# Hybrid transformer block with FFNs, gated delta scan and attention stages

A Trainium2 kernel in Tile, and a series of changes to it. Each change is traced through the code, then its result is given.

The kernel runs an FFN, a mixing stage, a second FFN and a second attention stage over 528 and then 512 token columns, with features on the partitions. The matmuls with fed weights are done in three passes over operands split into high and low parts; weight pieces pass through `feed` and `fed` in order. `bank()` hands out the eight PSUM banks by rotating over a group string, and a bank is free again once its tile has been read. The normalisation sums for the two FFNs and the mixing stage are kept in `accq`, turned into a rate per token by `token_rsqrt`, and spread over all partitions by `rows` into `R` or `R2`. Dependencies recorded on every tile give the semaphore waits between TensorE, VectorE, ScalarE, GpSimd and the DMA queues.

## The inputs

The reference program's inputs, by name, type and shape:

~~~text
x: float32 [1, 512, 1024]
meta_tokens: float32 [16, 1024]
ffn1_norm: float32 [1, 1024]
ffn1_w_gate: float32 [1, 1024, 2816]
ffn1_w_up: float32 [1, 1024, 2816]
ffn1_w_down: float32 [1, 2816, 1024]
mix_norm: float32 [1, 1024]
w_in: float32 [1, 1024, 4528]
q_norm: float32 [1, 256]
w_uq: float32 [1, 256, 768]
kv_norm: float32 [1, 128]
w_ukv: float32 [1, 128, 1024]
w_mla_o: float32 [1, 512, 1024]
conv_w: float32 [1, 4, 1536]
a_log: float32 [1, 8]
dt_bias: float32 [1, 8]
gdn_norm: float32 [1, 64]
w_gdn_o: float32 [1, 512, 1024]
w_out: float32 [1, 1024, 1024]
ffn2_norm: float32 [1, 1024]
ffn2_w_gate: float32 [1, 1024, 2816]
ffn2_w_up: float32 [1, 1024, 2816]
ffn2_w_down: float32 [1, 2816, 1024]
final_norm: float32 [1024]
c_2: float32 [1, 1024]
w_ada_2: float32 [1, 1024, 3072]
b_ada_2: float32 [1, 3072]
norm_gain_2: float32 [1, 1024]
w_in_2: float32 [1, 1024, 3096]
b_nsa_gate_2: float32 [1, 24]
q_gain_a_2: float32 [1, 64]
k_gain_a_2: float32 [1, 64]
sinks_2: float32 [1, 8]
q_gain_b_2: float32 [1, 64]
k_gain_cmp_2: float32 [1, 64]
k_gain_sel_2: float32 [1, 64]
k_gain_win_2: float32 [1, 64]
cmp_pos_k_2: float32 [1, 32, 64]
cmp_pos_v_2: float32 [1, 32, 64]
w_cmp_k1_2: float32 [1, 2048, 256]
w_cmp_k2_2: float32 [1, 256, 64]
w_cmp_v1_2: float32 [1, 2048, 256]
w_cmp_v2_2: float32 [1, 256, 64]
w_out_2: float32 [1, 1024, 1024]
rel_bias_2: float32 [32, 16]
~~~

## The kernel

This version passes the check below. Parts that the changes do not touch are left out, as marked.

~~~python
import math
from contextlib import ExitStack
from itertools import chain
import numpy as np
import concourse.bass as bass
import concourse.tile as tile
from concourse import mybir
F32 = mybir.dt.float32
F32R = mybir.dt.float32r
U8 = mybir.dt.uint8
AF = mybir.ActivationFunctionType
ALU = mybir.AluOpType
AX = mybir.AxisListType
PSUM = bass.MemoryType.PSUM
DRAM = bass.MemoryType.DRAM
NM = 16
S = 512
NT = S + NM
D = 1024
KD = 8
FF = 2816
KF = FF // 128
HF = KF // 2
EPS = 1e-6
BIG = 1e30
XB = [(NM + 128 * i, 128) for i in range(4)]
MB = (0, NM)
HALVES = [(0, 264), (264, 264)]
FULL = [(0, 512)]
BA_C, Q_C, K_C, V_C, CQ_C, CKV_C, Z_C, GM_C, GG_C = "ba", "q", "k", "v", "cq", "ckv", "z", "gm", "gg"
WIN_ORDER = ["k0", "k1", "k2", "k3", "q0", "q1", "q2", "q3", "v0", "v1", "v2", "v3", "cq0", "cq1", "ckv", "ba",
             "z0", "z1", "z2", "z3"] + [f"gm{i}" for i in range(8)] + [f"gg{i}" for i in range(8)]
def _cols(w, m):
    k = w.shape[0] // 128
    n = w.shape[1] // 128
    return np.ascontiguousarray(w.reshape(k, 128, n, 128).transpose(2, 1, 0, 3))
def _vec(v):
    return np.ascontiguousarray(v.reshape(-1, 128).T)
class Pack:
    def __init__(self):
        self.parts, self.at, self.n = [], {}, 0
    def add(self, name, a):
        a = np.asarray(a, np.float32).reshape(128, -1)
        self.at[name] = (self.n, a.shape[1])
        self.parts.append(a)
        self.n += a.shape[1]
    def get(self):
        return np.ascontiguousarray(np.concatenate(self.parts, 1))
def _t5_bucket(n):
    n = np.maximum(n, 0)
    nf = np.maximum(n, 1).astype(np.float32)
    large = 16 + (np.log(nf / np.float32(16)) / np.float32(math.log(8.0)) * np.float32(16)).astype(np.int32)
    return np.where(n < 16, n, np.minimum(large, 31))
# ... lines 54 to 169 left out
def weave(main, side=(), rate=1.0):
    side, due = iter(side), 0.0
    for _ in main:
        due += rate
        while due >= 1:
            next(side, None)
            due -= 1
    for _ in side:
        pass
def body(tc, A, out, VAT, CAT, tap=lambda name, ap: None):
    nc = tc.nc
    V, SC, G, T, SY = nc.vector, nc.scalar, nc.gpsimd, nc.tensor, nc.sync
    es = ExitStack()
    def pool(name, bufs=1, side="left", st=es, **k):
        return st.enter_context(tc.tile_pool(name=name, bufs=bufs, side=side, **k))
    def scope():
        st = ExitStack()
        es.callback(st.close)
        return st
# ... lines 189 to 192 left out
    big = pool("big")
    sm = pool("small", 3)
    def col(t, at, n, j=None):
        o, w = at[n]
        return t[:, o:o + w] if j is None else t[:, o + j:o + j + 1]
    cst = const.tile([128, A["cst0"].shape[1]], F32, name="cst")
    vec = const.tile([128, A["vec"].shape[1]], F32, name="vec")
    C = lambda n: col(cst, CAT, n)
    W = lambda n, j=None: col(vec, VAT, n, j)
# ... lines 202 to 204 left out
    hT = hp.tile([128, KD, NT], F32, name="hT")
    SY.dma_start(out=vec, in_=A["vec"])
    for k in range(KD):
        SY.dma_start(out=hT[:, k], in_=A["xT"][:, k])
    SC.dma_start(out=cst, in_=A["cst0"])
    turn = {}
    ALL = "01234567"
    def bank(group=ALL):
        i = turn.get(group, 0)
        turn[group] = i + 1
        b = group[i % len(group)]
        return psum.tile([128, 512], F32, tag="b" + b, name="b" + b)
    feed, fed = [], []
    def split_weights(src, shape):
        n = int(np.prod(shape[1:]))
        raw = wp.tile([128, 1024], F32, tag="wraw", name="wraw", bufs=4)
        hi = wp.tile([128, 1024], F32R, tag="whi", name="whi", bufs=2)
        lo = wp.tile([128, 1024], F32R, tag="wlo", name="wlo", bufs=2)
        if len(shape) == 3:
            v3 = lambda t: t[:, :n].rearrange("p (a b) -> p a b", a=shape[1])
        else:
            v3 = lambda t: t[:, :n]
        SY.dma_start(out=v3(raw), in_=src)
        SC.activation(hi[:, :n], raw[:, :n], AF.Copy)
        V.tensor_sub(lo[:, :n], raw[:, :n], hi[:, :n].bitcast(F32))
        return v3(hi), v3(lo)
    AHEAD = 1
    def next_w():
        while feed and len(fed) <= AHEAD:
            fed.append(split_weights(*feed.pop(0)))
        return fed.pop(0)
    def feed_block(src, K):
        for o in range(0, K, 8):
            n = min(8, K - o)
            feed.append((src[:, o:o + n], (128, n, 128)))
    def split_x(hi, lo, src, scale=None):
        if scale is None:
            SC.activation(hi, src, AF.Copy)
            V.tensor_sub(lo, src, hi.bitcast(F32))
        else:
            SC.activation(hi, src, AF.Copy, scale=scale)
            V.scalar_tensor_tensor(lo, src, scale, hi.bitcast(F32), op0=ALU.mult, op1=ALU.subtract)
    def mm3(ps, wh, wl, xh, xl, start, stop):
        T.matmul(ps, lhsT=wh, rhs=xh, start=start, stop=False)
        T.matmul(ps, lhsT=wh, rhs=xl, start=False, stop=False)
        T.matmul(ps, lhsT=wl, rhs=xh, start=False, stop=stop)
    def mm_steps(banks, K, xh, xl, halves):
        k = 0
        while k < K:
            wh, wl = next_w()
            n = wh.shape[1]
            for kk in range(n):
                c = k + kk
                for b, (o, m) in zip(banks, halves):
                    T.matmul(b[:, :m], lhsT=wh[:, kk], rhs=xh[:, c, o:o + m], start=c == 0, stop=False)
                for b, (o, m) in zip(banks, halves):
                    T.matmul(b[:, :m], lhsT=wh[:, kk], rhs=xl[:, c, o:o + m], start=False, stop=False)
                for b, (o, m) in zip(banks, halves):
                    T.matmul(b[:, :m], lhsT=wl[:, kk], rhs=xh[:, c, o:o + m], start=False, stop=c == K - 1)
                if kk % 2:
                    yield
            k += n
    def mm_block(*args):
        for _ in mm_steps(*args):
            pass
    def rpow(dst, src):
        G.tensor_tensor(out=dst, in0=src, in1=C("mhalf")[0:src.shape[0], 0:src.shape[1]], op=ALU.pow)
    def token_rsqrt(acc, blocks, nfeat, name, grp=ALL):
        p = bank(grp)
        for j, (o, n) in enumerate(blocks):
            T.matmul(p[:n, j:j + 1], lhsT=acc[:, o:o + n], rhs=ones[:, 0:1], start=True, stop=True)
        nb = len(blocks)
        v = sm.tile([128, 8], F32, tag="tv", name="tv")
        r = sm.tile([128, 8], F32, tag=name, name=name, bufs=1)
        if nb > 4:
            V.memset(v[:, 4:5], 1.0)
            V.tensor_scalar(v[:NM, 4:5], p[:NM, 4:5], 1.0 / nfeat, EPS, op0=ALU.mult, op1=ALU.add)
        V.tensor_scalar(v[:, 0:4], p[:, 0:4], 1.0 / nfeat, EPS, op0=ALU.mult, op1=ALU.add)
        rpow(r[:, :nb], v[:, :nb])
        return r
    def rows(dst, r, meta, grp=ALL):
        dg = sm.tile([128, 4, 128], F32, tag="diag", name="diag", bufs=1)
        V.tensor_tensor(out=dg, in0=ident.unsqueeze(1).to_broadcast([128, 4, 128]),
                        in1=r[:, 0:4].unsqueeze(2).to_broadcast([128, 4, 128]), op=ALU.mult)
        p = bank(grp)
        T.matmul(p, lhsT=ones, rhs=dg.rearrange("p a b -> p (a b)"), start=True, stop=True)
        o = NM if meta else 0
        SC.activation(dst[:, o:o + S], p, AF.Copy)
        if meta:
            d2 = sm.tile([NM, NM], F32, tag="diag2", name="diag2", bufs=1)
            V.tensor_scalar(d2, ident[:NM, :NM], r[:NM, 4:5], None, op0=ALU.mult)
            p2 = bank(grp)
            T.matmul(p2[:, :NM], lhsT=ones[:NM, :], rhs=d2, start=True, stop=True)
            SC.activation(dst[:, 0:NM], p2[:, :NM], AF.Copy)
    def add_square(acc, src, first, tp):
        if first:
            SC.activation(acc, src, AF.Square)
        else:
            q = tp.tile([128, src.shape[1]], F32, tag="sq", name="sq", bufs=2)
            SC.activation(q, src, AF.Square)
            V.tensor_add(acc, acc, q)
    def feed_ffn(n):
        for hf in range(2):
            for m in range(HF):
                for q in range(2):
                    feed_block(A["wgu" + n][hf * HF + m, q], KD)
            for m in range(KD):
                feed_block(A["wdn" + n][m, :, hf * HF:(hf + 1) * HF], HF)
    feed_ffn("1")
    for i in range(len(WIN_ORDER)):
        feed_block(A["win"][i], KD)
    def ffn(h, n_tok, o0, halves, R, xh, xl, done, step=None):
        with ExitStack() as st:
            gp = pool("ffn_g", st=st)
            tp = pool("ffn_t", 2, st=st)
            gh = gp.tile([128, HF, n_tok], F32R, name="gh")
            gl = gp.tile([128, HF, n_tok], F32R, name="gl")
            for hf in range(2):
                for m in range(HF):
                    pg = [bank() for _ in halves]
                    mm_block(pg, KD, xh, xl, halves)
                    pu = [bank() for _ in halves]
                    mm_block(pu, KD, xh, xl, halves)
                    g = tp.tile([128, n_tok], F32, tag="g", name="g")
                    u = tp.tile([128, n_tok], F32, tag="u", name="u")
                    t = tp.tile([128, n_tok], F32, tag="t", name="t")
                    for b, (o, w) in zip(pg, halves):
                        V.tensor_mul(g[:, o:o + w], b[:, :w], R[:, o:o + w])
                    SC.activation(t, g, AF.Tanh, scale=0.5)
                    for b, (o, w) in zip(pu, halves):
                        V.tensor_mul(u[:, o:o + w], b[:, :w], R[:, o:o + w])
                    V.scalar_tensor_tensor(g, t, 1.0, g, op0=ALU.add, op1=ALU.mult)
                    V.tensor_mul(u, u, g)
                    split_x(gh[:, m], gl[:, m], u)
                    if step:
                        step()
                for m in range(KD):
                    pd = [bank() for _ in halves]
                    mm_block(pd, HF, gh, gl, halves)
                    for b, (o, w) in zip(pd, halves):
                        hs = h[:, m, o0 + o:o0 + o + w]
                        V.scalar_tensor_tensor(hs, b[:, :w], 0.25, hs, op0=ALU.mult, op1=ALU.add)
                    if hf == 1:
                        done(m, tp)
    R = big.tile([128, NT], F32, name="R")
    accq = big.tile([128, NT], F32, name="accq")
    xst = scope()
    xp = pool("xg", side="right", st=xst)
    xh = xp.tile([128, KD, NT], F32R, name="xh")
    xl = xp.tile([128, KD, NT], F32R, name="xl")
    for k in range(KD):
        split_x(xh[:, k], xl[:, k], hT[:, k], W("ffn1_norm", k))
    for k in range(KD):
        add_square(accq, hT[:, k], k == 0, sm)
    rows(R, token_rsqrt(accq, XB + [MB], D, "r1"), True)
    def next1(m, tp):
        add_square(accq, hT[:, m], m == 0, tp)
    ffn(hT, NT, 0, HALVES, R, xh, xl, next1)
    R2 = big.tile([128, NT], F32, name="R2")
    hD = dram.tile([128, KD, S], F32, name="hD")
    for m in range(KD):
        split_x(xh[:, m], xl[:, m], hT[:, m], W("mix_norm", m))
        SY.dma_start(out=hD[:, m], in_=hT[:, m, NM:])
    rows(R2, token_rsqrt(accq, XB + [MB], D, "r2"), True)
    tap("h1", hT)
    if tap("stop1", None):
        return es.close()
    hst.close()
    bD = dram.tile([16, 128 * 384], F32, name="bD")
    with ExitStack() as st:
        tp = pool("bias", 1, st=st)
        c5 = tp.tile([128, A["cst3"].shape[1]], F32, name="c5", bufs=1)
        SC.dma_start(out=c5, in_=A["cst3"])
        rel = tp.tile([32, 16], F32, name="rel", bufs=1)
        SC.dma_start(out=rel, in_=A["rel"])
        bv = tp.tile([16, 768], F32, name="bv", bufs=1)
        for a in range(2):
            p = bank()
            T.matmul(p[:16, 0:384], lhsT=rel, rhs=col(c5, CAT, "t5")[:32, a * 384:a * 384 + 384], start=True, stop=True)
            V.tensor_add(bv[:, a * 384:a * 384 + 384], p[:16, 0:384], col(c5, CAT, "t5m")[:16, a * 384:a * 384 + 384])
        for a in range(2):
            SC.dma_start(out=bD[8 * a:8 * a + 8].rearrange("h (r c) -> h r c", r=128),
                         in_=bv[8 * a:8 * a + 8, a * 384:a * 384 + 384].unsqueeze(1).to_broadcast([8, 128, 384]))
    feed.append((A["wmv"], (128, 512)))
    for hp in range(4):
        feed.append((A["wml"][hp], (128, 640)))
    for w in ("wgo", "wmo"):
        for m in range(KD):
            feed_block(A[w][m], 4)
    for m in range(KD):
        feed_block(A["wo"][m], KD)
    feed_ffn("2")
    gst, mst, s2st, ost = scope(), scope(), scope(), scope()
    kp = pool("mixed", st=gst)
    zs = kp.tile([128, 4, S], F32, name="zs")
    og = kp.tile([128, 4, S], F32, name="og")
    thD = dram.tile([128, 16, S], F32, name="thD")
    kp = pool("keep", st=mst)
    qh = kp.tile([128, 2, S], F32R, name="qh")
    ql = kp.tile([128, 2, S], F32R, name="ql")
    ch = kp.tile([128, NT], F32R, name="ch")
    cl = kp.tile([128, NT], F32R, name="cl")
    krope = kp.tile([128, NT], F32, name="krope")
    cm = kp.tile([128, A["cst2"].shape[1]], F32, name="cm")
    SC.dma_start(out=cm, in_=A["cst2"])
    CM = lambda n: col(cm, CAT, n)
    s2p = pool("s2", st=s2st)
    s2 = s2p.tile([128, 12, NT], F32, name="s2")
    msk = s2p.tile([128, 7, 2, 128], U8, name="msk")
    ba = s2p.tile([16, NT], F32, name="ba")
    gtp = pool("gate_t", 2, side="right", st=ost)
    cq = gtp.tile([128, 2, S], F32, name="cq", bufs=1)
    ckv = gtp.tile([128, NT], F32, name="ckv", bufs=1)
    def win(name, banks, tp, cin):
        key = name.rstrip("0123456789")
        j = int(name[len(key):] or 0)
        halves = HALVES if key in ("q", "k", "v", "ba", "ckv") else [(NM, S)]
        pp = [bank(banks) for _ in halves]
        yield from mm_steps(pp, KD, xh, xl, halves)
        if key in ("q", "k", "v"):
            i = {"q": 0, "k": 4, "v": 8}[key] + j
            for p, (o, w) in zip(pp, HALVES):
                V.tensor_mul(cin[:, 3 + o:3 + o + w], p[:, :w], R2[:, o:o + w])
            y = tp.tile([128, NT], F32, tag="cy", name="cy")
            V.tensor_scalar(y, cin[:, 0:NT], W("conv", 4 * i), None, op0=ALU.mult)
            for tpn in range(1, 4):
                V.scalar_tensor_tensor(y, cin[:, tpn:tpn + NT], W("conv", 4 * i + tpn), y, op0=ALU.mult, op1=ALU.add)
            t = tp.tile([128, NT], F32, tag="ct", name="ct")
            SC.activation(t, y, AF.Tanh, scale=0.5)
            V.scalar_tensor_tensor(s2[:, i], t, 1.0, y, op0=ALU.add, op1=ALU.mult)
        elif key == "ba":
            for p, (o, w) in zip(pp, HALVES):
                V.tensor_mul(ba[:, o:o + w], p[0:16, :w], R2[0:16, o:o + w])
                V.tensor_mul(krope[64:128, o:o + w], p[64:128, :w], R2[64:128, o:o + w])
        elif key == "ckv":
            for p, (o, w) in zip(pp, HALVES):
                V.tensor_mul(ckv[:, o:o + w], p[:, :w], R2[:, o:o + w])
        elif key == "cq":
            V.tensor_mul(cq[:, j], pp[0], R2[:, NM:])
        elif key == "z":
            zr = gtp.tile([128, S], F32, tag="gr", name="zr", bufs=3)
            V.tensor_mul(zr, pp[0], R2[:, NM:])
            t = gtp.tile([128, S], F32, tag="gt", name="zt")
            SC.activation(t, zr, AF.Tanh, scale=0.5)
            V.scalar_tensor_tensor(zs[:, j], t, 1.0, zr, op0=ALU.add, op1=ALU.mult)
            G.tensor_scalar(zs[:, j], zs[:, j], W("gdn_norm", 0), 0.5, op0=ALU.mult, op1=ALU.mult)
        else:
            gr = gtp.tile([128, S], F32, tag="gr", name="gr", bufs=3)
            V.tensor_mul(gr, pp[0], R2[:, NM:])
            SC.activation(gr, gr, AF.Tanh, scale=0.5)
            SY.dma_start(out=thD[:, j + (8 if key == "gg" else 0)], in_=gr)
    N_FIRST = 16
    with ExitStack() as st:
        tp = pool("conv_t", 2, side="right", st=st)
        cins = [tp.tile([128, NT + 3], F32, name=f"cin{i}", bufs=1) for i in range(3)]
        for c in cins:
            V.memset(c[:, 0:3], 0.0)
        for lv in range(7):
            mf = gtp.tile([128, 2, 128], F32, tag="gt", name="mf")
            SC.dma_start(out=mf, in_=A["msk"][:, lv])
            G.tensor_copy(msk[:, lv], mf)
        for bi, name in enumerate(WIN_ORDER[:N_FIRST]):
            for _ in win(name, ALL, tp, cins[bi % 3]):
                pass
    bc4 = lambda ap, n=4: ap.unsqueeze(1).to_broadcast([ap.shape[0], n, ap.shape[1]])
    hb = lambda ap, n=64: ap.unsqueeze(2).to_broadcast([ap.shape[0], ap.shape[1], n])
    v3 = lambda ap, n: ap.rearrange("p (a b) -> p a b", a=n)
    bk = {"side": "4567", "tree": ("2", "3")}
    def latent():
        grp = bk["side"]
        aq = sm.tile([128, NT], F32, tag="sq", name="aq", bufs=2)
        SC.activation(aq[:, :S], cq[:, 0], AF.Square)
        aq2 = sm.tile([128, NT], F32, tag="sq", name="aq2", bufs=2)
        SC.activation(aq2[:, :S], cq[:, 1], AF.Square)
        V.tensor_add(aq[:, :S], aq[:, :S], aq2[:, :S])
        yield
        rq = token_rsqrt(aq, [(128 * i, 128) for i in range(4)], 256, "rq", grp)
        akv = sm.tile([128, NT], F32, tag="sq", name="akv", bufs=2)
        SC.activation(akv, ckv, AF.Square)
        yield
        rkv = token_rsqrt(akv, XB + [MB], 128, "rkv", grp)
        V.tensor_mul(krope[64:128], krope[64:128], CM("tabk")[64:128])
        kr = gtp.tile([128, NT], F32, tag="gt", name="kr")
# ... lines 488 to 491 left out
        rw = gtp.tile([128, NT], F32, tag="gr", name="rw", bufs=3)
        rows(rw, rq, False, grp)
        yield
        for k in range(2):
            V.tensor_mul(cq[:, k], cq[:, k], rw[:, :S])
            split_x(qh[:, k], ql[:, k], cq[:, k], W("q_norm", k))
        yield
        rw = gtp.tile([128, NT], F32, tag="gr", name="rw2", bufs=3)
        rows(rw, rkv, True, grp)
        yield
        V.tensor_mul(ckv, ckv, rw)
        split_x(ch, cl, ckv, W("kv_norm", 0))
        yield
    gp = pool("gdn", st=s2st)
    tpa = pool("gdn_a", 1, st=s2st)
    pools = {False: tpa}
    cg = gp.tile([128, A["cst1"].shape[1]], F32, name="cg")
    SC.dma_start(out=cg, in_=A["cst1"])
    CG = lambda n: col(cg, CAT, n)
    beta = gp.tile([128, 5, 8], F32, name="beta")
    sa = gp.tile([128, 5, 8], F32, name="sa")
    e1 = gp.tile([128, 5, 8], F32, name="e1")
    e2 = gp.tile([128, 5, 8], F32, name="e2")
    se = gp.tile([128, 5, 8], F32, name="se")
    ea = gp.tile([128, 8], F32, name="ea")
    gg = gp.tile([128, 5, 8], F32, name="gg")
    gs = gp.tile([128, 128], F32, name="gs")
    ge = gp.tile([128, 128], F32, name="ge")
    egl = gp.tile([128, 4, 4], F32, name="egl")
    be = gp.tile([128, 5, 8], F32, name="be")
    nb = gp.tile([128, 5, 8], F32, name="nb")
    hbeta = gp.tile([128, 5, 8], F32, name="hbeta")
# ... lines 524 to 526 left out
    def rates():
        p = bank(bk["side"])
        V.memset(p[:, 0:80], 0.0)
        for j, (o, n) in enumerate(XB + [MB]):
            T.transpose(p[:n, j * 16:j * 16 + 16], ba[:, o:o + n], ident[:16, :16])
        pv = v3(p[:, 0:80], 5)
        SC.activation(beta, pv[:, :, 0:8], AF.Tanh, scale=0.5)
        V.tensor_scalar(beta, beta, 0.5, 0.5, op0=ALU.mult, op1=ALU.add)
        V.tensor_tensor(out=sa, in0=pv[:, :, 8:16], in1=bc4(W("dt_bias"), 5), op=ALU.add)
        yield
        SC.activation(e1, sa, AF.Abs)
        SC.activation(e1, e1, AF.Exp, scale=-1.0)
        V.tensor_scalar(e2, e1, 2.0, None, op0=ALU.add)
        V.reciprocal(e2, e2)
# ... lines 541 to 576 left out
    TREE = ("NTt", "Tm", "U", "AT", "dt", "p1s", "on", "us", "wT")
    def tl(nm, bufs=1, meta=False):
        if meta:
            return tpa.tile([NM, 4 * NM], F32, tag=nm + "m", name=nm, bufs=bufs)
        return pools[nm in TREE].tile([128, 512], F32, tag=nm, name=nm, bufs=bufs)
    lvb = lambda q, i: bank(bk["tree"][q][i % len(bk["tree"][q])])
    def chunk_inputs(b, d):
# ... lines 584 to 587 left out
        ss = tpa.tile([128, 24], F32, tag="ss", name="ss", bufs=2)
        rs = tpa.tile([128, 24], F32, tag="rs", name="rs", bufs=2)
# ... lines 590 to 732 left out
    def scan(b, d):
# ... lines 734 to 758 left out
        if b != 3:
# ... lines 760 to 763 left out
            new = tpa.tile([128, 4, 64], F32, tag="St", name="St", bufs=2)
# ... lines 765 to 773 left out
        ss = tpa.tile([128, 24], F32, tag="ss", name="sso", bufs=2)
        rs = tpa.tile([128, 24], F32, tag="rs", name="rso", bufs=2)
# ... lines 776 to 798 left out
    D_ = {b: {} for b in (4, 0, 1, 2, 3)}
# ... lines 800 to 821 left out
    QB, SB, TB, OB = "01", "234", "56", "7"
# ... lines 823 to 825 left out
    Vt = mp.tile([128, 5, 512], F32, name="Vt")
    NK = 4
    Kh = [tq.tile([128, NT], F32R, name=f"Kh{i}", bufs=1) for i in range(NK)]
    Kl = [tq.tile([128, NT], F32R, name=f"Kl{i}", bufs=1) for i in range(NK)]
# ... lines 830 to 839 left out
    def project(h):
# ... lines 841 to 848 left out
        q = tq.tile([128, S], F32, tag="q", name="q")
        V.scalar_tensor_tensor(q, p, -(96.0 ** -0.5), CM("tabk")[:, NM:], op0=ALU.mult, op1=ALU.mult)
        Q[h] = tq.tile([128, S], F32R, tag="Qh", name="Qh"), tq.tile([128, S], F32R, tag="Ql", name="Ql")
# ... lines 852 to 859 left out
    def scores(hp, d):
        d["pn"] = []
        for h in (2 * hp, 2 * hp + 1):
            i3 = h % NK
            Qh, Ql = Q.pop(h)
            pn = mp.tile([128, 4, NT], F32, tag="pn", name="pn", bufs=4)
            d["pn"].append(pn)
            for i in (3, 2, 1, 0):
                nk = NM + 128 * (i + 1)
                parts = [(0, nk)] if nk <= 512 else [(0, 264), (264, 264)]
                mx = sm.tile([128, 4], F32, tag="mx", name="mx", bufs=6)
# ... lines 871 to 885 left out
    def outputs(hp, d):
# ... lines 887 to 890 left out
        for par in range(2):
# ... lines 892 to 894 left out
            t = mp.tile([NM, S], F32, tag=f"M{par}", name="Mt", bufs=1)
# ... lines 896 to 899 left out
        for js in ((0,), (1,), (2, 3)):
            Pt = []
            for par in range(2):
# ... lines 903 to 908 left out
                t = mp.tile([128, o], F32, tag=f"P{js[0]}{par}", name="Pt", bufs=1)
# ... lines 910 to 918 left out
            def weighted(js=js, Pt=Pt):
                if js[0] == 0:
                    for par in range(2):
                        T.matmul(po[rs[par]], lhsT=Vt[:NM, 4, vs[par]], rhs=Mt[par], start=True, stop=False)
                o = 0
                for j in js:
                    for par in range(2):
                        T.matmul(po[rs[par], j * 128:], lhsT=Vt[:, j, vs[par]], rhs=Pt[par][:, o:o + S - j * 128], start=False, stop=j == 3)
                    o += S - j * 128
# ... lines 928 to 941 left out
    ogh, ogl = m1.tile([128, 4, S], F32R, name="ogh"), m1.tile([128, 4, S], F32R, name="ogl")
    yg = m1.tile([128, KD, S], F32, name="yg")
    def merge_gdn():
        for j in range(4):
            split_x(ogh[:, j], ogl[:, j], og[:, j])
        yield
        for m in range(KD):
            SY.dma_start(out=yg[:, m], in_=thD[:, 8 + m])
        for m in range(KD):
            p = bank("01")
            yield from mm_steps([p], 4, ogh, ogl, FULL)
            V.scalar_tensor_tensor(yg[:, m], yg[:, m], 1.0, p, op0=ALU.add, op1=ALU.mult)
# ... lines 954 to 958 left out
    x2st, h2st = scope(), scope()
    x2p = pool("xg2", side="right", st=x2st)
    xh = x2p.tile([128, KD, S], F32R, name="xh2")
    xl = x2p.tile([128, KD, S], F32R, name="xl2")
    h2p = pool("h2", side="right", st=h2st)
    h2 = h2p.tile([128, KD, S], F32, name="h2")
    with ExitStack() as st:
        tp = pool("merge", 1, st=st)
        omh, oml = tp.tile([128, 4, S], F32R, name="omh"), tp.tile([128, 4, S], F32R, name="oml")
        mh, ml = tp.tile([128, KD, S], F32R, name="mh"), tp.tile([128, KD, S], F32R, name="ml")
        for j in range(4):
            split_x(omh[:, j], oml[:, j], om[:, j])
        for m in range(KD):
            ta = tp.tile([128, S], F32, tag="ta", name="ta", bufs=2)
            SY.dma_start(out=ta, in_=thD[:, m])
            p = bank()
            mm_block([p], 4, omh, oml, FULL)
            V.scalar_tensor_tensor(ta, ta, 1.0, p, op0=ALU.add, op1=ALU.mult)
            V.tensor_add(ta, ta, yg[:, m])
            split_x(mh[:, m], ml[:, m], ta)
        for m in range(KD):
            SY.dma_start(out=h2[:, m], in_=hD[:, m])
        for m in range(KD):
            p = bank()
            mm_block([p], KD, mh, ml, FULL)
            V.scalar_tensor_tensor(h2[:, m], p, 0.5, h2[:, m], op0=ALU.mult, op1=ALU.add)
            add_square(accq[:, :S], h2[:, m], m == 0, sm)
            split_x(xh[:, m], xl[:, m], h2[:, m], W("ffn2_norm", m))
    m1st.close()
    gst.close()
    XS = [(128 * i, 128) for i in range(4)]
    rows(R, token_rsqrt(accq, XS, D, "r3"), False)
    tap("h2", h2)
    if tap("stop5", None):
        return es.close()
    ast = scope()
    apl = pool("ada", side="right", st=ast)
    madd = apl.tile([128, 3, 1024], F32, name="madd")
    csil = apl.tile([128, 8], F32, name="csil")
    SC.activation(csil, W("c"), AF.Tanh, scale=0.5)
    V.tensor_scalar(csil, csil, 0.5, 0.5, op0=ALU.mult, op1=ALU.add)
    V.tensor_mul(csil, csil, W("c"))
    ada_todo = [(k, q) for k in range(KD) for q in range(3)]
    def ada_step():
        if not ada_todo:
            return
        k, q = ada_todo.pop(0)
        raw = apl.tile([128, 1024], F32, tag="wada", name="wada", bufs=2)
        SY.dma_start(out=raw, in_=A["wada"][k, :, q * 1024:(q + 1) * 1024])
        if k == 0:
            V.tensor_scalar(madd[:, q], raw, csil[:, 0:1], None, op0=ALU.mult)
        else:
            V.scalar_tensor_tensor(madd[:, q], raw, csil[:, k:k + 1], madd[:, q], op0=ALU.mult, op1=ALU.add)
    accx = accq[:, :S]
    accf = R2[:, :S]
    def next2(m, tp):
        add_square(accx, h2[:, m], m == 0, tp)
        q = tp.tile([128, S], F32, tag="sq", name="sqf", bufs=2)
        SC.activation(q, h2[:, m], AF.Square, scale=W("final_norm", m))
        if m == 0:
            V.tensor_copy(accf, q)
        else:
            V.tensor_add(accf, accf, q)
    tok = lambda c0, n: [feed.append((A["w2t"][2 * k:2 * k + 2, :, c0:c0 + n].rearrange("k p c -> p k c"), (128, 2, n)))
                         for k in range(4)]
    tok(512, 512)
# ... lines 1025 to 1027 left out
    for i in range(10):
        feed_block(A["w2f"][i], KD)
    for n in "kv":
        for c in range(4):
            feed.append((A["wc1" + n][:, 4 * c:4 * c + 4], (128, 4, 256)))
    for m in range(KD):
        feed_block(A["wo2"][m], KD)
    def step2():
        ada_step()
        if len(ada_todo) > 20:
            ada_step()
    ffn(h2, S, 0, FULL, R, xh, xl, next2, step2)
    tap("h3", h2)
    if tap("stop6", None):
        return es.close()
    bp = pool("b2")
    mod = bp.tile([128, 24], F32, name="mod")
# ... lines 1045 to 1049 left out
    g2 = bp.tile([128, 8], F32, name="g2")
    V.scalar_tensor_tensor(g2, mod[:, 8:16], 1.0, W("ng2"), op0=ALU.add, op1=ALU.mult)
    V.tensor_mul(g2, g2, W("final_norm"))
    hgate = bp.tile([128, 8], F32, name="hgate")
    V.tensor_scalar(hgate, mod[:, 16:24], 0.5, None, op0=ALU.mult)
    p = bank()
    for j, (o, n) in enumerate(XS):
        T.matmul(p[:, j:j + 1], lhsT=accx[:, o:o + n], rhs=ones[:, 0:1], start=True, stop=True)
        T.matmul(p[:, 4 + j:5 + j], lhsT=accf[:, o:o + n], rhs=ones[:, 0:1], start=True, stop=True)
    ssv = bp.tile([128, 8], F32, name="ssv")
    rf = bp.tile([128, 8], F32, name="rf")
# ... lines 1061 to 1067 left out
    V.tensor_mul(rf[:, 4:8], ssv[:, 4:8], rf[:, 0:4])
    rows(R, rf[:, 4:8], False)
    for m in range(KD):
        a = sm.tile([128, NT], F32, tag="sq", name="hm", bufs=2)[:, :S]
        V.scalar_tensor_tensor(a, h2[:, m], g2[:, m:m + 1], R[:, :S], op0=ALU.mult, op1=ALU.mult)
        SC.activation(xh[:, m], a, AF.Identity, bias=mod[:, m:m + 1])
        V.scalar_tensor_tensor(xl[:, m], a, mod[:, m:m + 1], xh[:, m].bitcast(F32), op0=ALU.add, op1=ALU.subtract)
    rows(R2, rf[:, 0:4], False)
    xD = dram.tile([128, KD, S], F32, name="xD")
# ... lines 1077 to 1083 left out
    KAh, KAl, KWh, KWl, KSh, KSl = ([bp.tile([128, n], F32R, name=f"{nm}{g}") for g in range(2)] for nm, n in
                                    (("KAh", S), ("KAl", S), ("KWh", S), ("KWl", S), ("KSh", S + 32), ("KSl", S + 32)))
    VT = {nm: bp.tile([128, 4, 128], F32, name=nm) for nm in ("va", "vs", "vw")}
    qan = bp.tile([128, 4, 512], F32, name="qan")
    qbn = bp.tile([128, 4, 512], F32, name="qbn")
    zz = bp.tile([128, 8, S], F32, name="zz")
    GB = bp.tile([128, 4, 24], F32, name="GB")
    VC = [bp.tile([128, 4, 64], F32, name=f"vc{g}") for g in range(2)]
    for t in VC:
        G.memset(t, 0.0)
    qga = bp.tile([128, 2], F32, name="qga")
    V.tensor_scalar(qga[:, 0:1], W("q_gain_a_2", 0), -0.125, None, op0=ALU.mult)
    V.tensor_scalar(qga[:, 1:2], W("q_gain_b_2", 0), -0.125, None, op0=ALU.mult)
    nsink = bp.tile([128, 8], F32, name="nsink")
    V.tensor_scalar(nsink, W("sinks_2"), -1.0, None, op0=ALU.mult)
    PG, TG = "0123", "4567"
    with ExitStack() as st:
        tp = pool("pr_t", 2, st=st)
        def tok_group(n):
            pp = [bank(PG) for _ in range(4)]
            for k2 in range(4):
                wh, wl = next_w()
                for kk in range(2):
                    k = 2 * k2 + kk
                    for tb in range(4):
                        t = slice(tb * 128, tb * 128 + 128)
                        T.matmul(pp[tb][:, :n], lhsT=xh[:, k, t], rhs=wh[:, kk], start=k == 0, stop=False)
                        T.matmul(pp[tb][:, :n], lhsT=xh[:, k, t], rhs=wl[:, kk], start=False, stop=False)
                        T.matmul(pp[tb][:, :n], lhsT=xl[:, k, t], rhs=wh[:, kk], start=False, stop=k == 7)
            return pp
        def head_norm(ps, n):
            sq = tp.tile([128, 512], F32, tag="hsq", name="hsq")
            r = tp.tile([128, 16], F32, tag="hr", name="hr", bufs=4)
            o = 0
            for p in ps:
                w = p.shape[1]
                SC.activation(sq[:, o:o + w], p, AF.Square)
                o += w
            V.reduce_sum(r[:, 0:n], v3(sq[:, :o], n), axis=AX.X)
            V.tensor_scalar(r[:, 0:n], r[:, 0:n], 1.0 / 64, EPS, op0=ALU.mult, op1=ALU.add)
            rpow(r[:, 8:8 + n], r[:, 0:n])
            return r[:, 8:8 + n]
        def key_norm(pp, o, r_of, dst_h, dst_l, off, gain):
            kns = []
            for tb in range(4):
                kn = tp.tile([128, 2, 2, 64], F32, tag="knd", name="knd", bufs=4)
                src = v3(pp[tb][:, o:o + 128], 2).unsqueeze(2).to_broadcast([128, 2, 2, 64])
                V.tensor_tensor(out=kn, in0=src, in1=r_of[tb].unsqueeze(2).unsqueeze(3).to_broadcast([128, 2, 2, 64]), op=ALU.mult)
                kns.append(kn)
            for g in range(2):
                p = bank(TG)
                for tb in range(4):
                    T.transpose(p[:, tb * 128:tb * 128 + 128], kns[tb][:, g].rearrange("p a b -> p (a b)"), ident)
                split_x(dst_h[g][:, off:off + S], dst_l[g][:, off:off + S], p, gain)
# ... lines 1138 to 1164 left out
        for i in range(10):
            p = bank(PG)
            mm_block([p], KD, xh, xl, FULL)
            if i < 2:
                kt = tp.tile([128, S], F32, tag="kt", name="kt")
                SC.activation(kt, p, AF.Copy)
                k2 = tp.tile([128, 2, S], F32, tag="kc2", name="kc2")
# ... lines 1172 to 1176 left out
            else:
                t = tp.tile([128, S], F32, tag="zt", name="zt")
                SC.activation(t, p, AF.Tanh, scale=0.5)
                V.scalar_tensor_tensor(zz[:, i - 2], t, 1.0, p, op0=ALU.add, op1=ALU.mult)
        for ci, nm in enumerate("kv"):
            w2 = tp.tile([128, 2, 64], F32, tag="wc2", name="wc2")
            SC.dma_start(out=w2, in_=A["wc2" + nm])
            fl = tp.tile([128, 16, 2, 32], F32, tag="fl", name="fl", bufs=1)
# ... lines 1185 to 1192 left out
            fh = tp.tile([128, 1024], F32R, tag="fh", name="fh", bufs=1)
            fo = tp.tile([128, 1024], F32R, tag="fo", name="fo", bufs=1)
# ... lines 1195 to 1204 left out
            hd = tp.tile([64, 256], F32, tag="hd", name="hd")
# ... lines 1206 to 1210 left out
            hT_ = tp.tile([128, 128], F32, tag="hdT", name="hdT")
# ... lines 1212 to 1219 left out
            else:
                sq = tp.tile([64, 64], F32, tag="csq", name="csq")
                r = tp.tile([64, 4], F32, tag="cr", name="cr")
# ... lines 1223 to 1225 left out
                kd = tp.tile([64, 2, 64], F32, tag="kd", name="kd")
# ... lines 1227 to 1239 left out
    yt = yp.tile([128, 8, S], F32, name="yt")
    def skew(h):
        return bD[h, 0:128 * 383].rearrange("(t c) -> t c", t=128)[:, 0:256]
    SG, RG, OG = "0123", "45", "67"
    with ExitStack() as st:
        tp = pool("at_t", 1, st=st)
        rs = [slice(64 * par, 64 * par + 64) for par in range(2)]
        def normalise(pn, i, cols, r, f):
            V.reciprocal(r, r)
            G.tensor_scalar(pn[:, i, cols], pn[:, i, cols], r, f, op0=ALU.mult, op1=ALU.mult)
        def evacuate(par, dst, src):
            if par:
                SC.activation(dst, src, AF.Copy)
            else:
                V.tensor_copy(dst, src)
        def queries(qn, hp):
            p = bank(RG)
            for tb in range(4):
                T.transpose(p[:, tb * 128:tb * 128 + 128], qn[:, tb, hp * 128:hp * 128 + 128], ident)
            return p
        shared = {}
        def queries_a(hp):
            p = queries(qan, hp)
            qh = tp.tile([128, S], F32R, tag="qs", name="qh", bufs=4)
            ql = tp.tile([128, S], F32R, tag="qs", name="ql", bufs=4)
            split_x(qh, ql, p, qga[:, 0:1])
            shared[hp] = qh, ql
        def queries_b(hp):
            p = queries(qbn, hp)
            qs = []
            for par in range(2):
                q = tp.tile([128, S], F32R, tag="qs", name="qs", bufs=4)
                hi, lo = rs[par], rs[1 - par]
                SC.activation(q[hi], p[hi], AF.Copy, scale=qga[hi, 1:2])
                V.scalar_tensor_tensor(q[lo], p[hi], qga[hi, 1:2], q[hi].bitcast(F32), op0=ALU.mult, op1=ALU.subtract)
                qs.append(q)
            shared[4 + hp] = qs
        def scores_a(hp, d):
            g = hp // 2
            ba_ = []
            for par in range(2):
                t = tp.tile([128, 256], F32, tag=f"ba{par}", name="ba_", bufs=2)
# ... lines 1282 to 1285 left out
            for par in range(2):
# ... lines 1287 to 1290 left out
                pn = tp.tile([128, 4, 512], F32, tag="pn", name="pna", bufs=4)
                mx = tp.tile([128, 8], F32, tag="mx", name="mxa", bufs=4)
# ... lines 1293 to 1306 left out
        def outputs_a(hp, d):
# ... lines 1308 to 1310 left out
            for part in (pair[:4], pair[4:]):
                Pt = []
                for par in range(2):
# ... lines 1314 to 1317 left out
                    t = tp.tile([128, 512], F32, tag=f"P0{par}", name="Pa", bufs=1)
# ... lines 1319 to 1329 left out
        bias = [tp.tile([128, 512], F32, name=f"bias{i}") for i in range(4)]
# ... lines 1331 to 1333 left out
        def scores_b(hp, br, d):
# ... lines 1335 to 1341 left out
            for par in range(2):
# ... lines 1343 to 1347 left out
                pn = tp.tile([128, 4, 512], F32, tag="pn", name="pnb", bufs=4)
                mx = tp.tile([128, 8, 4], F32, tag="mxb", name="mxb", bufs=4)
                d["pn"].append(pn)
                if br == 0:
                    pc = tp.tile([128, 4, 32], F32, tag="pc", name="pc", bufs=4)
# ... lines 1353 to 1380 left out
        def outputs_b(hp, br, d):
            g = hp // 2
            if br == 0:
# ... lines 1384 to 1387 left out
                pct = tp.tile([128, 256], F32, tag="pct", name="pct", bufs=2)
# ... lines 1389 to 1393 left out
            for js in ((0,), (1,), (2, 3)):
                Pt = []
                for par in range(2):
# ... lines 1397 to 1402 left out
                    t = tp.tile([128, o], F32, tag=f"P{js[0]}{par}", name="Pb", bufs=1)
# ... lines 1404 to 1409 left out
                def late_pv(js=js, Pt=Pt):
                    if br == 0 and js[0] == 0:
                        for i in range(4):
                            for par in range(2):
                                T.matmul(po[rs[par], i * 128:i * 128 + 128], lhsT=VC[g][:, i], rhs=pct[:, par * 128:par * 128 + 128],
                                         start=i == 0, stop=False)
                    o = 0
                    for j in js:
                        for par in range(2):
                            T.matmul(po[rs[par], j * 128:], lhsT=vt[:, j, g * 64:g * 64 + 64], rhs=Pt[par][:, o:o + S - j * 128],
                                     start=False, stop=br == 1 and j == 3)
                        o += S - j * 128
# ... lines 1422 to 1439 left out
    with ExitStack() as st:
        op = pool("out", 2, st=st)
        yh, yl = op.tile([128, KD, S], F32R, name="yh", bufs=1), op.tile([128, KD, S], F32R, name="yl", bufs=1)
        for m in range(KD):
            split_x(yh[:, m], yl[:, m], yt[:, m])
        for m in range(KD):
            xt = op.tile([128, S], F32, tag="xt", name="xt", bufs=3)
# ... lines 1447 to 1452 left out
def kernel(**inputs):
# ... lines 1454 to 1458 left out
    for name, a in arrays.items():
        key = f"in_{name}_dram"
        feeds[key] = np.ascontiguousarray(a)
        A[name] = nc.dram_tensor(key, a.shape, mybir.dt.from_np(a.dtype), kind="ExternalInput").ap()
    out = nc.dram_tensor("out_0_dram", (KD, 128, S), F32, kind="ExternalOutput").ap()
# ... lines 1464 to 1468 left out
~~~

## The check

Each version is built for the chip and then run in the instruction-level simulator with its race detector on. The run must end, and the outputs must be finite and agree with the reference within bounds. A version can fail by a data race (a PSUM bank conflict among them), a semaphore race, a deadlock, NaN or inf, wrong values, a read of memory that it has not written, or a refusal by the build. The simulator fills memory that was never written with NaN and refuses most reads of bytes that still belong to an earlier tile. Tile gives a tile its slot at its first write; tiles of one tag take their slots in the order in which the code first writes them, while other ready work may be reordered; a deadlock over slots is found when the kernel is built.

## Change 1, to the kernel above

~~~diff
--- before.py
+++ after.py
@@ -229,9 +229,11 @@
         V.tensor_sub(lo[:, :n], raw[:, :n], hi[:, :n].bitcast(F32))
         return v3(hi), v3(lo)
     AHEAD = 1
-    def next_w():
+    def prefetch():
         while feed and len(fed) <= AHEAD:
             fed.append(split_weights(*feed.pop(0)))
+    def next_w():
+        prefetch()
         return fed.pop(0)
     def feed_block(src, K):
         for o in range(0, K, 8):
@@ -313,7 +315,7 @@
     feed_ffn("1")
     for i in range(len(WIN_ORDER)):
         feed_block(A["win"][i], KD)
-    def ffn(h, n_tok, o0, halves, R, xh, xl, done, step=None):
+    def ffn(h, n_tok, o0, halves, R, xh, xl, scales, done, step=None):
         with ExitStack() as st:
             gp = pool("ffn_g", st=st)
             tp = pool("ffn_t", 2, st=st)
@@ -325,6 +327,8 @@
                     mm_block(pg, KD, xh, xl, halves)
                     pu = [bank() for _ in halves]
                     mm_block(pu, KD, xh, xl, halves)
+                    if hf == m == 0:
+                        scales()
                     g = tp.tile([128, n_tok], F32, tag="g", name="g")
                     u = tp.tile([128, n_tok], F32, tag="u", name="u")
                     t = tp.tile([128, n_tok], F32, tag="t", name="t")
@@ -353,38 +357,41 @@
     xh = xp.tile([128, KD, NT], F32R, name="xh")
     xl = xp.tile([128, KD, NT], F32R, name="xl")
     for k in range(KD):
+        if k == 1:
+            prefetch()
         split_x(xh[:, k], xl[:, k], hT[:, k], W("ffn1_norm", k))
-    for k in range(KD):
-        add_square(accq, hT[:, k], k == 0, sm)
-    rows(R, token_rsqrt(accq, XB + [MB], D, "r1"), True)
+    def scales1():
+        for k in range(KD):
+            add_square(accq, hT[:, k], k == 0, sm)
+        rows(R, token_rsqrt(accq, XB + [MB], D, "r1"), True)
     def next1(m, tp):
         add_square(accq, hT[:, m], m == 0, tp)
-    ffn(hT, NT, 0, HALVES, R, xh, xl, next1)
+    ffn(hT, NT, 0, HALVES, R, xh, xl, scales1, next1)
     R2 = big.tile([128, NT], F32, name="R2")
     hD = dram.tile([128, KD, S], F32, name="hD")
     for m in range(KD):
         split_x(xh[:, m], xl[:, m], hT[:, m], W("mix_norm", m))
         SY.dma_start(out=hD[:, m], in_=hT[:, m, NM:])
-    rows(R2, token_rsqrt(accq, XB + [MB], D, "r2"), True)
     tap("h1", hT)
     if tap("stop1", None):
         return es.close()
     hst.close()
     bD = dram.tile([16, 128 * 384], F32, name="bD")
-    with ExitStack() as st:
-        tp = pool("bias", 1, st=st)
-        c5 = tp.tile([128, A["cst3"].shape[1]], F32, name="c5", bufs=1)
-        SC.dma_start(out=c5, in_=A["cst3"])
-        rel = tp.tile([32, 16], F32, name="rel", bufs=1)
-        SC.dma_start(out=rel, in_=A["rel"])
-        bv = tp.tile([16, 768], F32, name="bv", bufs=1)
-        for a in range(2):
-            p = bank()
-            T.matmul(p[:16, 0:384], lhsT=rel, rhs=col(c5, CAT, "t5")[:32, a * 384:a * 384 + 384], start=True, stop=True)
-            V.tensor_add(bv[:, a * 384:a * 384 + 384], p[:16, 0:384], col(c5, CAT, "t5m")[:16, a * 384:a * 384 + 384])
-        for a in range(2):
-            SC.dma_start(out=bD[8 * a:8 * a + 8].rearrange("h (r c) -> h r c", r=128),
-                         in_=bv[8 * a:8 * a + 8, a * 384:a * 384 + 384].unsqueeze(1).to_broadcast([8, 128, 384]))
+    def distances():
+        with ExitStack() as st:
+            tp = pool("bias", 1, side="right", st=st)
+            c5 = tp.tile([128, A["cst3"].shape[1]], F32, name="c5")
+            SC.dma_start(out=c5, in_=A["cst3"])
+            rel = tp.tile([32, 16], F32, name="rel")
+            SC.dma_start(out=rel, in_=A["rel"])
+            bv = tp.tile([16, 768], F32, name="bv")
+            for a in range(2):
+                p = bank()
+                T.matmul(p[:16, 0:384], lhsT=rel, rhs=col(c5, CAT, "t5")[:32, a * 384:a * 384 + 384], start=True, stop=True)
+                V.tensor_add(bv[:, a * 384:a * 384 + 384], p[:16, 0:384], col(c5, CAT, "t5m")[:16, a * 384:a * 384 + 384])
+            for a in range(2):
+                SC.dma_start(out=bD[8 * a:8 * a + 8].rearrange("h (r c) -> h r c", r=128),
+                             in_=bv[8 * a:8 * a + 8, a * 384:a * 384 + 384].unsqueeze(1).to_broadcast([8, 128, 384]))
     feed.append((A["wmv"], (128, 512)))
     for hp in range(4):
         feed.append((A["wml"][hp], (128, 640)))
@@ -421,6 +428,10 @@
         halves = HALVES if key in ("q", "k", "v", "ba", "ckv") else [(NM, S)]
         pp = [bank(banks) for _ in halves]
         yield from mm_steps(pp, KD, xh, xl, halves)
+        if name == WIN_ORDER[0]:
+            rows(R2, token_rsqrt(accq, XB + [MB], D, "r2"), True)
+        if name == WIN_ORDER[1]:
+            distances()
         if key in ("q", "k", "v"):
             i = {"q": 0, "k": 4, "v": 8}[key] + j
             for p, (o, w) in zip(pp, HALVES):
@@ -987,7 +998,8 @@
     m1st.close()
     gst.close()
     XS = [(128 * i, 128) for i in range(4)]
-    rows(R, token_rsqrt(accq, XS, D, "r3"), False)
+    def scales2():
+        rows(R, token_rsqrt(accq, XS, D, "r3"), False)
     tap("h2", h2)
     if tap("stop5", None):
         return es.close()
@@ -1036,7 +1048,7 @@
         ada_step()
         if len(ada_todo) > 20:
             ada_step()
-    ffn(h2, S, 0, FULL, R, xh, xl, next2, step2)
+    ffn(h2, S, 0, FULL, R, xh, xl, scales2, next2, step2)
     tap("h3", h2)
     if tap("stop6", None):
         return es.close()
~~~

The change computes R and R2 inside the matmul sequences that need them, prefetches weights after the first split_x, and builds the bD bias table in distances() between win blocks. Two things are to be checked: whether R and R2 are completely written from the intended accq sums before ffn and win read them, and whether the right-side bias pool fits and closes in order while conv_t is open.

`ffn` calls `scales1` once, at `hf == m == 0`. It restarts `accq` at `k == 0` and sums the squares of eight `hT[:, k]`, which only the later down loop rewrites. `rows` with `meta` fills columns 16 to 527 and 0 to 15, all 528, before the multiplies that read `R`. `pg` holds b0 and b1, `pu` b2 and b3, `scales1` b4 to b6, so none of its banks waits for a reader of `R`. The second call takes four successive banks and writes the 512 columns `FULL` reads, from the merge loop's sums. `R2` is written in block `k0`, ahead of the `cin` multiplies, from `next1`'s sums over the final `hT`. Both are complete.

`bias` opens on the right after `conv_t` and closes inside `distances()`, so the order is last in, first out. `rel`, `bv` and the two 768-column tables of `c5` need 9,280 bytes per partition. The other tiles printed as open sum to about 171,000, and the Trainium skill's SBUF page gives about 208 KiB usable. Roughly 32,000 remain for `cst`, `vec` and `cm`, whose widest printed slice is `tabk` at 2,112. On the sizes printed, the pool fits.

Verdict: it passes the check.

Result: the version passed the check.

## Change 2, on top of change 1

~~~diff
--- before.py
+++ after.py
@@ -204,9 +204,6 @@
     hp = pool("h", st=hst)
     hT = hp.tile([128, KD, NT], F32, name="hT")
     SY.dma_start(out=vec, in_=A["vec"])
-    for k in range(KD):
-        SY.dma_start(out=hT[:, k], in_=A["xT"][:, k])
-    SC.dma_start(out=cst, in_=A["cst0"])
     turn = {}
     ALL = "01234567"
     def bank(group=ALL):
@@ -229,15 +226,15 @@
         V.tensor_sub(lo[:, :n], raw[:, :n], hi[:, :n].bitcast(F32))
         return v3(hi), v3(lo)
     AHEAD = 1
-    def prefetch():
-        while feed and len(fed) <= AHEAD:
+    def prefetch(n):
+        while feed and len(fed) < n:
             fed.append(split_weights(*feed.pop(0)))
     def next_w():
-        prefetch()
+        prefetch(AHEAD + 1)
         return fed.pop(0)
-    def feed_block(src, K):
-        for o in range(0, K, 8):
-            n = min(8, K - o)
+    def feed_block(src, K, step=8):
+        for o in range(0, K, step):
+            n = min(step, K - o)
             feed.append((src[:, o:o + n], (128, n, 128)))
     def split_x(hi, lo, src, scale=None):
         if scale is None:
@@ -309,7 +306,7 @@
         for hf in range(2):
             for m in range(HF):
                 for q in range(2):
-                    feed_block(A["wgu" + n][hf * HF + m, q], KD)
+                    feed_block(A["wgu" + n][hf * HF + m, q], KD, 8 if feed else 4)
             for m in range(KD):
                 feed_block(A["wdn" + n][m, :, hf * HF:(hf + 1) * HF], HF)
     feed_ffn("1")
@@ -322,13 +319,12 @@
             gh = gp.tile([128, HF, n_tok], F32R, name="gh")
             gl = gp.tile([128, HF, n_tok], F32R, name="gl")
             for hf in range(2):
+                late = None
                 for m in range(HF):
                     pg = [bank() for _ in halves]
                     mm_block(pg, KD, xh, xl, halves)
                     pu = [bank() for _ in halves]
                     mm_block(pu, KD, xh, xl, halves)
-                    if hf == m == 0:
-                        scales()
                     g = tp.tile([128, n_tok], F32, tag="g", name="g")
                     u = tp.tile([128, n_tok], F32, tag="u", name="u")
                     t = tp.tile([128, n_tok], F32, tag="t", name="t")
@@ -356,14 +352,20 @@
     xp = pool("xg", side="right", st=xst)
     xh = xp.tile([128, KD, NT], F32R, name="xh")
     xl = xp.tile([128, KD, NT], F32R, name="xl")
-    for k in range(KD):
-        if k == 1:
-            prefetch()
-        split_x(xh[:, k], xl[:, k], hT[:, k], W("ffn1_norm", k))
+    warm = sm.tile([128, 8], F32, tag="tv", name="warm")
+    V.memset(warm, 0.0)
+    SC.activation(warm, warm, AF.Tanh)
+    for k0, n in ((0, 1), (1, 1), (2, 2), (4, 2), (6, 2)):
+        SY.dma_start(out=hT[:, k0:k0 + n], in_=A["xT"][:, k0:k0 + n])
+        if k0 in (0, 2):
+            prefetch(1 + k0 // 2)
+        for k in range(k0, k0 + n):
+            split_x(xh[:, k], xl[:, k], hT[:, k], W("ffn1_norm", k))
+    SY.dma_start(out=cst, in_=A["cst0"])
     def scales1():
         for k in range(KD):
             add_square(accq, hT[:, k], k == 0, sm)
-        rows(R, token_rsqrt(accq, XB + [MB], D, "r1"), True)
+        rows(R, token_rsqrt(accq, XB + [MB], D, "r1", "67"), True, "67")
     def next1(m, tp):
         add_square(accq, hT[:, m], m == 0, tp)
     ffn(hT, NT, 0, HALVES, R, xh, xl, scales1, next1)
@@ -381,7 +383,7 @@
         with ExitStack() as st:
             tp = pool("bias", 1, side="right", st=st)
             c5 = tp.tile([128, A["cst3"].shape[1]], F32, name="c5")
-            SC.dma_start(out=c5, in_=A["cst3"])
+            SY.dma_start(out=c5, in_=A["cst3"])
             rel = tp.tile([32, 16], F32, name="rel")
             SC.dma_start(out=rel, in_=A["rel"])
             bv = tp.tile([16, 768], F32, name="bv")
@@ -413,7 +415,7 @@
     cl = kp.tile([128, NT], F32R, name="cl")
     krope = kp.tile([128, NT], F32, name="krope")
     cm = kp.tile([128, A["cst2"].shape[1]], F32, name="cm")
-    SC.dma_start(out=cm, in_=A["cst2"])
+    SY.dma_start(out=cm, in_=A["cst2"])
     CM = lambda n: col(cm, CAT, n)
     s2p = pool("s2", st=s2st)
     s2 = s2p.tile([128, 12, NT], F32, name="s2")
@@ -472,7 +474,7 @@
             V.memset(c[:, 0:3], 0.0)
         for lv in range(7):
             mf = gtp.tile([128, 2, 128], F32, tag="gt", name="mf")
-            SC.dma_start(out=mf, in_=A["msk"][:, lv])
+            SY.dma_start(out=mf, in_=A["msk"][:, lv])
             G.tensor_copy(msk[:, lv], mf)
         for bi, name in enumerate(WIN_ORDER[:N_FIRST]):
             for _ in win(name, ALL, tp, cins[bi % 3]):
@@ -517,7 +519,7 @@
     tpa = pool("gdn_a", 1, st=s2st)
     pools = {False: tpa}
     cg = gp.tile([128, A["cst1"].shape[1]], F32, name="cg")
-    SC.dma_start(out=cg, in_=A["cst1"])
+    SY.dma_start(out=cg, in_=A["cst1"])
     CG = lambda n: col(cg, CAT, n)
     beta = gp.tile([128, 5, 8], F32, name="beta")
     sa = gp.tile([128, 5, 8], F32, name="sa")
@@ -999,7 +1001,7 @@
     gst.close()
     XS = [(128 * i, 128) for i in range(4)]
     def scales2():
-        rows(R, token_rsqrt(accq, XS, D, "r3"), False)
+        rows(R, token_rsqrt(accq, XS, D, "r3", "67"), False, "67")
     tap("h2", h2)
     if tap("stop5", None):
         return es.close()
~~~

The change interleaves the hT loads with split_x and weight prefetches, halves the first weight block, moves several constant loads to SY, assigns banks 67 to scales1 and scales2, and edits ffn around scales(). Two things are to be checked: whether the fed pieces arrive in the order and sizes mm_steps consumes, and whether R is written before each ffn reads it.

At the first `feed_block` call `feed` is empty, so `8 if feed else 4` gives two pieces of four k-tiles; every later call gets 8. `prefetch(1)` and `prefetch(2)` fill `fed` to two in feed order, which matches the two slots of `whi` and `wlo`. `mm_steps` reads `n = wh.shape[1]`, so `c` runs 0 to 3 and then 4 to 7, with `start` at 0 and `stop` at 7. The pieces fit.

In the lines printed, `R` is written only through `rows`: in `scales1`, in `scales2`, and after both `ffn` calls from `rf`. The diff deletes `if hf == m == 0:` and `scales()` from `ffn` and adds only `late = None`, which nothing reads. `ffn` receives `scales` and never calls it.

At `hf` 0 and `m` 0, `V.tensor_mul(g[:, o:o + w], b[:, :w], R[:, o:o + w])` reads columns 0 to 263 of a tile without an earlier writer, so there is nothing to wait for. On a chip the gate would be scaled by leftover bytes. `scales2` is lost likewise, but its `ffn` call comes later; the first unwritten read is here.

Verdict: it reads memory that it has not written, or goes out of bounds.

Result: the version read memory that it had not written, or went out of bounds.

~~~text
RuntimeError: Attempt to read data for sbuf tensor R_79 (id: 9) accessed memory that's uninitialized
~~~

## Change 3, on top of change 1

This one passes the check and is taken as given; later changes start from it.

~~~diff
--- before.py
+++ after.py
@@ -204,9 +204,6 @@
     hp = pool("h", st=hst)
     hT = hp.tile([128, KD, NT], F32, name="hT")
     SY.dma_start(out=vec, in_=A["vec"])
-    for k in range(KD):
-        SY.dma_start(out=hT[:, k], in_=A["xT"][:, k])
-    SC.dma_start(out=cst, in_=A["cst0"])
     turn = {}
     ALL = "01234567"
     def bank(group=ALL):
@@ -229,15 +226,15 @@
         V.tensor_sub(lo[:, :n], raw[:, :n], hi[:, :n].bitcast(F32))
         return v3(hi), v3(lo)
     AHEAD = 1
-    def prefetch():
-        while feed and len(fed) <= AHEAD:
+    def prefetch(n):
+        while feed and len(fed) < n:
             fed.append(split_weights(*feed.pop(0)))
     def next_w():
-        prefetch()
+        prefetch(AHEAD + 1)
         return fed.pop(0)
-    def feed_block(src, K):
-        for o in range(0, K, 8):
-            n = min(8, K - o)
+    def feed_block(src, K, step=8):
+        for o in range(0, K, step):
+            n = min(step, K - o)
             feed.append((src[:, o:o + n], (128, n, 128)))
     def split_x(hi, lo, src, scale=None):
         if scale is None:
@@ -309,7 +306,7 @@
         for hf in range(2):
             for m in range(HF):
                 for q in range(2):
-                    feed_block(A["wgu" + n][hf * HF + m, q], KD)
+                    feed_block(A["wgu" + n][hf * HF + m, q], KD, 8 if feed else 4)
             for m in range(KD):
                 feed_block(A["wdn" + n][m, :, hf * HF:(hf + 1) * HF], HF)
     feed_ffn("1")
@@ -322,24 +319,28 @@
             gh = gp.tile([128, HF, n_tok], F32R, name="gh")
             gl = gp.tile([128, HF, n_tok], F32R, name="gl")
             for hf in range(2):
+                late = None
                 for m in range(HF):
                     pg = [bank() for _ in halves]
                     mm_block(pg, KD, xh, xl, halves)
+                    if late:
+                        scales()
+                        late()
                     pu = [bank() for _ in halves]
                     mm_block(pu, KD, xh, xl, halves)
-                    if hf == m == 0:
-                        scales()
-                    g = tp.tile([128, n_tok], F32, tag="g", name="g")
-                    u = tp.tile([128, n_tok], F32, tag="u", name="u")
-                    t = tp.tile([128, n_tok], F32, tag="t", name="t")
-                    for b, (o, w) in zip(pg, halves):
-                        V.tensor_mul(g[:, o:o + w], b[:, :w], R[:, o:o + w])
-                    SC.activation(t, g, AF.Tanh, scale=0.5)
-                    for b, (o, w) in zip(pu, halves):
-                        V.tensor_mul(u[:, o:o + w], b[:, :w], R[:, o:o + w])
-                    V.scalar_tensor_tensor(g, t, 1.0, g, op0=ALU.add, op1=ALU.mult)
-                    V.tensor_mul(u, u, g)
-                    split_x(gh[:, m], gl[:, m], u)
+                    def gated(m=m, pg=pg, pu=pu):
+                        g = tp.tile([128, n_tok], F32, tag="g", name="g")
+                        u = tp.tile([128, n_tok], F32, tag="u", name="u")
+                        t = tp.tile([128, n_tok], F32, tag="t", name="t")
+                        for b, (o, w) in zip(pg, halves):
+                            V.tensor_mul(g[:, o:o + w], b[:, :w], R[:, o:o + w])
+                        SC.activation(t, g, AF.Tanh, scale=0.5)
+                        for b, (o, w) in zip(pu, halves):
+                            V.tensor_mul(u[:, o:o + w], b[:, :w], R[:, o:o + w])
+                        V.scalar_tensor_tensor(g, t, 1.0, g, op0=ALU.add, op1=ALU.mult)
+                        V.tensor_mul(u, u, g)
+                        split_x(gh[:, m], gl[:, m], u)
+                    late = gated if hf == m == 0 else gated()
                     if step:
                         step()
                 for m in range(KD):
@@ -356,14 +357,20 @@
     xp = pool("xg", side="right", st=xst)
     xh = xp.tile([128, KD, NT], F32R, name="xh")
     xl = xp.tile([128, KD, NT], F32R, name="xl")
-    for k in range(KD):
-        if k == 1:
-            prefetch()
-        split_x(xh[:, k], xl[:, k], hT[:, k], W("ffn1_norm", k))
+    warm = sm.tile([128, 8], F32, tag="tv", name="warm")
+    V.memset(warm, 0.0)
+    SC.activation(warm, warm, AF.Tanh)
+    for k0, n in ((0, 1), (1, 1), (2, 2), (4, 2), (6, 2)):
+        SY.dma_start(out=hT[:, k0:k0 + n], in_=A["xT"][:, k0:k0 + n])
+        if k0 in (0, 2):
+            prefetch(1 + k0 // 2)
+        for k in range(k0, k0 + n):
+            split_x(xh[:, k], xl[:, k], hT[:, k], W("ffn1_norm", k))
+    SY.dma_start(out=cst, in_=A["cst0"])
     def scales1():
         for k in range(KD):
             add_square(accq, hT[:, k], k == 0, sm)
-        rows(R, token_rsqrt(accq, XB + [MB], D, "r1"), True)
+        rows(R, token_rsqrt(accq, XB + [MB], D, "r1", "67"), True, "67")
     def next1(m, tp):
         add_square(accq, hT[:, m], m == 0, tp)
     ffn(hT, NT, 0, HALVES, R, xh, xl, scales1, next1)
@@ -381,7 +388,7 @@
         with ExitStack() as st:
             tp = pool("bias", 1, side="right", st=st)
             c5 = tp.tile([128, A["cst3"].shape[1]], F32, name="c5")
-            SC.dma_start(out=c5, in_=A["cst3"])
+            SY.dma_start(out=c5, in_=A["cst3"])
             rel = tp.tile([32, 16], F32, name="rel")
             SC.dma_start(out=rel, in_=A["rel"])
             bv = tp.tile([16, 768], F32, name="bv")
@@ -413,7 +420,7 @@
     cl = kp.tile([128, NT], F32R, name="cl")
     krope = kp.tile([128, NT], F32, name="krope")
     cm = kp.tile([128, A["cst2"].shape[1]], F32, name="cm")
-    SC.dma_start(out=cm, in_=A["cst2"])
+    SY.dma_start(out=cm, in_=A["cst2"])
     CM = lambda n: col(cm, CAT, n)
     s2p = pool("s2", st=s2st)
     s2 = s2p.tile([128, 12, NT], F32, name="s2")
@@ -472,7 +479,7 @@
             V.memset(c[:, 0:3], 0.0)
         for lv in range(7):
             mf = gtp.tile([128, 2, 128], F32, tag="gt", name="mf")
-            SC.dma_start(out=mf, in_=A["msk"][:, lv])
+            SY.dma_start(out=mf, in_=A["msk"][:, lv])
             G.tensor_copy(msk[:, lv], mf)
         for bi, name in enumerate(WIN_ORDER[:N_FIRST]):
             for _ in win(name, ALL, tp, cins[bi % 3]):
@@ -517,7 +524,7 @@
     tpa = pool("gdn_a", 1, st=s2st)
     pools = {False: tpa}
     cg = gp.tile([128, A["cst1"].shape[1]], F32, name="cg")
-    SC.dma_start(out=cg, in_=A["cst1"])
+    SY.dma_start(out=cg, in_=A["cst1"])
     CG = lambda n: col(cg, CAT, n)
     beta = gp.tile([128, 5, 8], F32, name="beta")
     sa = gp.tile([128, 5, 8], F32, name="sa")
@@ -999,7 +1006,7 @@
     gst.close()
     XS = [(128 * i, 128) for i in range(4)]
     def scales2():
-        rows(R, token_rsqrt(accq, XS, D, "r3"), False)
+        rows(R, token_rsqrt(accq, XS, D, "r3", "67"), False, "67")
     tap("h2", h2)
     if tap("stop5", None):
         return es.close()
~~~

## Change 4, on top of change 3

~~~diff
--- before.py
+++ after.py
@@ -479,7 +479,7 @@
             V.memset(c[:, 0:3], 0.0)
         for lv in range(7):
             mf = gtp.tile([128, 2, 128], F32, tag="gt", name="mf")
-            SY.dma_start(out=mf, in_=A["msk"][:, lv])
+            SC.dma_start(out=mf, in_=A["msk"][:, lv])
             G.tensor_copy(msk[:, lv], mf)
         for bi, name in enumerate(WIN_ORDER[:N_FIRST]):
             for _ in win(name, ALL, tp, cins[bi % 3]):
@@ -524,7 +524,7 @@
     tpa = pool("gdn_a", 1, st=s2st)
     pools = {False: tpa}
     cg = gp.tile([128, A["cst1"].shape[1]], F32, name="cg")
-    SY.dma_start(out=cg, in_=A["cst1"])
+    SC.dma_start(out=cg, in_=A["cst1"])
     CG = lambda n: col(cg, CAT, n)
     beta = gp.tile([128, 5, 8], F32, name="beta")
     sa = gp.tile([128, 5, 8], F32, name="sa")
~~~

The change issues the msk staging loads into mf and the cst1 load into cg from the SC queue instead of SY. Two things are to be checked: whether each mf load waits for the G.tensor_copy that frees its gt slot without a circular wait on the SC queue, and whether cg is completely loaded before anything obtained through CG is read.

`gate_t` gives tag `gt` two slots, and the loop creates seven `mf` tiles. Load `lv` therefore waits until the `G.tensor_copy` of `lv - 2` has read its tile. That copy runs on G and needs its own load, which stands two loads earlier on the SC queue, and the storage of `msk`, which depends only on work coded before the loop. With SC held at load 2, copy 0 needs load 0 and nothing that is queued behind load 2. The same holds for loads 3 to 6, so every wait points backwards in the code and no circle forms. The load stays a plain copy on a hardware descriptor queue, as it was on SY; the conversion to `U8` is done by the G copy.

`cg` is one tile of `gp`, filled by a single `dma_start` over the whole tile. `CG` returns `col(cg, CAT, n)`, a slice of that same tile, so each reader on any engine, SC included, carries a read-after-write dependency on the load and waits for its full completion count. Changing the issuing queue leaves the bytes and the order against readers as they were.

Verdict: it passes the check.

Result: the version passed the check.

## Change 5, on top of change 3

~~~diff
--- before.py
+++ after.py
@@ -370,7 +370,7 @@
     def scales1():
         for k in range(KD):
             add_square(accq, hT[:, k], k == 0, sm)
-        rows(R, token_rsqrt(accq, XB + [MB], D, "r1", "67"), True, "67")
+        rows(R, token_rsqrt(accq, XB + [MB], D, "r1"), True)
     def next1(m, tp):
         add_square(accq, hT[:, m], m == 0, tp)
     ffn(hT, NT, 0, HALVES, R, xh, xl, scales1, next1)
~~~

The change lets token_rsqrt and rows in scales1 take their banks from the default ALL rotation instead of group 67. Two things are to be checked: whether every bank that scales1 takes can be released without waiting for the deferred gated() to read R, and whether the shifted ALL rotation leaves later bank() users, including scales2 on banks 6 and 7, with obtainable banks.

A `psum` tile is `[128, 512]` F32, 2 KiB per partition, one whole bank by the Trainium skill's PSUM page, so each of the tags `b0` to `b7` has one slot. In the first `ffn` call the ALL rotation starts at 0. For `m` 0, `pg` takes b0 and b1, `pu` takes b2 and b3, and `gated` is kept in `late`. For `m` 1, `pg` takes b4 and b5. Then `scales()` runs ahead of `late()`: `token_rsqrt` takes b6, `rows` takes b7, and `p2`, the ninth request, is b0 again.

b0 still holds the first half of the old `pg`. Its reader is the `V.tensor_mul` into `g`, which needs `R[:, 0:264]`. Columns 0 to 15 of `R` come only from `SC.activation(dst[:, 0:NM], p2[:, :NM], AF.Copy)`. So `p2` waits for b0, b0 for the multiply, the multiply for `R`, and `R` for `p2`.

Next, `pu` of `m` 1 asks for b1 and b2; b2 waits on the same columns of `R`, and the weight slots fill behind it. `scales2` keeps "67" and belongs to a later call; the circle closes before it.

Verdict: it deadlocks.

Result: the version deadlocked.

~~~text
DeadlockException: Deadlock detected!
Tile mf_4309 (needed by I-4310, InstDMACopy from kernel.py::482) is waiting for a slot of tag 'gt' of pool 'gate_t' (bufs=2); all of that tag's slots are held by mf_4303, mf_4306.
Tile b2_356 (needed by I-364, InstMatmult from kernel.py::258) is waiting for a slot of tag 'b2' (without tag= or offset=, a tile's tag is its name) of pool 'psum' (bufs=1); all of that tag's slots are held by b2_187.
Tile whi_426 (needed by I-429, InstActivation from kernel.py::225) is waiting for a slot of tag 'whi' (without tag= or offset=, a tile's tag is its name) of pool 'weights' (bufs=2); all of that tag's slots are held by whi_246, whi_358.
[cut]
~~~
